# A change to a kernel

A Trainium2 kernel in Tile. Each change is traced through the code before it is run; then its result is given, and at the end why.

## The inputs

From the reference program:

~~~python
D_MODEL = 1024
BATCH = 1
SEQ = 1024
DEPTH = 1
CHUNK = 64
HEAD_DIM = 64
N_HEADS_FOX = 8
N_HEADS_CHUNK = 8
WIDTH_FOX = N_HEADS_FOX * HEAD_DIM
WIDTH_CHUNK = N_HEADS_CHUNK * HEAD_DIM
LEFT_CHUNKS = 8
BAND_CHUNKS = LEFT_CHUNKS + 1
REL_CLIP = 128
Q_BLOCK = 128
D_FF = 2816
CONV_WIDTH = 3
LN_EPS = 1e-5
N_MOD = 6
PROJ_SIZES = (WIDTH_FOX, WIDTH_FOX, WIDTH_FOX, N_HEADS_FOX,
              WIDTH_CHUNK, WIDTH_CHUNK, WIDTH_CHUNK, D_MODEL, D_MODEL)
PROJ_COLS = sum(PROJ_SIZES)
kernel_name = "fox_chunkattn_gated_hybrid_deepnorm_adaln"
_drawn_inputs = setup_inputs
def setup_inputs(seed: int = 0) -> dict:
    key = jax.random.key(seed)
    ks = jax.random.split(key, 20)
    beta = (8.0 * DEPTH) ** -0.25
    f32 = jnp.float32
    nrm = lambda k, shape: jax.random.normal(k, shape, f32)
    col_scale = np.concatenate([
        np.ones(2 * WIDTH_FOX), beta * np.ones(WIDTH_FOX), 0.5 * np.ones(N_HEADS_FOX),
        np.ones(2 * WIDTH_CHUNK), beta * np.ones(WIDTH_CHUNK), np.ones(2 * D_MODEL)]).astype(np.float32)
    w_in = nrm(ks[2], (DEPTH, D_MODEL, PROJ_COLS)) * (D_MODEL ** -0.5) * jnp.asarray(col_scale)
    b_f = jnp.linspace(1.0, 5.0, N_HEADS_FOX, dtype=f32)[None, :] + 0.1 * nrm(ks[3], (DEPTH, N_HEADS_FOX))
    rel_bias = 0.5 * nrm(ks[4], (DEPTH, N_HEADS_CHUNK, 2 * REL_CLIP + 1))
    w_br_fox = nrm(ks[5], (DEPTH, WIDTH_FOX, D_MODEL)) * WIDTH_FOX ** -0.5
    w_br_chunk = nrm(ks[6], (DEPTH, WIDTH_CHUNK, D_MODEL)) * WIDTH_CHUNK ** -0.5
    w_out = nrm(ks[7], (DEPTH, D_MODEL, D_MODEL)) * (D_MODEL ** -0.5) * beta
    w_up = nrm(ks[8], (DEPTH, D_MODEL, 2 * D_FF)) * D_MODEL ** -0.5
    conv_w = 0.3 * nrm(ks[9], (DEPTH, CONV_WIDTH, 2 * D_FF)) + jnp.array([0.0, 0.0, 1.0], f32)[None, :, None]
    conv_b = 0.01 * nrm(ks[10], (DEPTH, 2 * D_FF))
    w_down = nrm(ks[11], (DEPTH, D_FF, D_MODEL)) * (D_FF ** -0.5) * beta
    w_ada = 0.2 * nrm(ks[12], (DEPTH, D_MODEL, N_MOD * D_MODEL)) * D_MODEL ** -0.5
    b_ada = 0.01 * nrm(ks[13], (DEPTH, N_MOD * D_MODEL))
    ln1_g = 1.0 + 0.05 * nrm(ks[14], (DEPTH, D_MODEL))
    ln1_b = 0.01 * nrm(ks[15], (DEPTH, D_MODEL))
    ln2_g = 1.0 + 0.05 * nrm(ks[16], (DEPTH, D_MODEL))
    ln2_b = 0.01 * nrm(ks[17], (DEPTH, D_MODEL))
    x = nrm(ks[0], (BATCH, SEQ, D_MODEL))
    c = nrm(ks[1], (BATCH, D_MODEL))
    return {"x": x, "c": c, "w_in": w_in, "b_f": b_f, "rel_bias": rel_bias,
            "w_br_fox": w_br_fox, "w_br_chunk": w_br_chunk, "w_out": w_out,
            "w_up": w_up, "conv_w": conv_w, "conv_b": conv_b, "w_down": w_down,
            "w_ada": w_ada, "b_ada": b_ada, "ln1_g": ln1_g, "ln1_b": ln1_b,
            "ln2_g": ln2_g, "ln2_b": ln2_b}
def setup_inputs(seed=0):
    import zlib
    import numpy as np
    out = dict(_drawn_inputs(seed))
    spreads = {}
    factors = {'rel_bias': 6.987, 'conv_b': 8.0, 'b_ada': 6.538, 'ln1_b': 5.338, 'ln2_b': 5.76}
    for name, (base, spread) in spreads.items():
        noise = np.random.default_rng([zlib.crc32(name.encode()), seed]).standard_normal(out[name].shape)
        drawn = base * np.exp(spread * noise) if base else spread * noise
        out[name] = __import__('jax').numpy.asarray(drawn.astype(out[name].dtype))
    for name, factor in factors.items():
        out[name] = (out[name] * factor).astype(out[name].dtype)
    return out
~~~

## The kernel

This version passes the check below. Parts that the changes do not touch are left out, as marked.

~~~python
import math
from itertools import chain, count, cycle
from contextlib import ExitStack
import numpy as np
import concourse.bass as bass
import concourse.tile as tile
from concourse import mybir
from concourse._compat import with_exitstack
F32 = mybir.dt.float32
F32R = mybir.dt.float32r
AF = mybir.ActivationFunctionType
ALU = mybir.AluOpType
PSUM = bass.MemoryType.PSUM
DRAM = bass.MemoryType.DRAM
P = 128
S = 1024
D = 1024
NT = S // P
KD = D // P
H = 512
DFF = 2816
NFF = DFF // P
NHEAD = 8
DH = 64
ALPHA = 2.0 ** 0.25
EPS = 1e-5
SCALE = 1.0 / math.sqrt(DH)
NEG = -1e30
BIG = 3e38
HEAD = 8
EARLY = 3
KEEP = 14
# ... lines 33 to 40 stand in the diff
    ve, se, pe, po, sy = nc.vector, nc.scalar, nc.tensor, nc.gpsimd, nc.sync
    uid = [0]
    def nm(s):
        uid[0] += 1
        return f"{s}_{uid[0]}"
    def opened(**kw):
        cm = tc.tile_pool(reuse_waits="tile", **kw)
        return cm, cm.__enter__()
    const = ctx.enter_context(tc.tile_pool(name="const", bufs=1))
    small = ctx.enter_context(tc.tile_pool(name="small", bufs=4))
    dram = ctx.enter_context(tc.tile_pool(name="dram", bufs=1, space=DRAM))
    wp = ctx.enter_context(tc.tile_pool(name="wp", bufs=2))
    def ctile(name, shape, src=None, dt=F32):
        t = const.tile(shape, dt, name=name, tag=name)
        if src is not None:
            se.dma_start(out=t, in_=src)
        return t
    ccol = ctile("ccol", [P, KD], a["c_col"])
    ident = ctile("ident", [P, P], a["ident"])
    ones = ctile("ones", [P, P])
    ve.memset(ones, 1.0)
    epst = ctile("epst", [P, 1])
    ve.memset(epst, EPS)
    bada = ctile("bada", [P, 48], a["b_ada_col"])
# ... lines 65 to 70 stand in the diff
    hx = dram.tile([KD, P, H], F32, name="hx", tag="hx")
    md = dram.tile([HEAD, 2, P, H], F32, name="md", tag="md")
    gm = dram.tile([KD, 2, P, H], F32, name="gm", tag="gm")
    yd = dram.tile([NFF, P, S], F32, name="yd", tag="yd")
    fd = dram.tile([NHEAD * NT, P], F32, name="fd", tag="fd")
    def load_w(src, shape):
        st = wp.tile(shape, F32, name=nm("ws"), tag="ws")
        sy.dma_start(out=st, in_=src)
        return st
    def split(st, shape, pool=None):
        n = 2 if pool is None else 1
        hi = (pool or wp).tile(shape, F32R, name=nm("wh"), tag="wh", bufs=n)
        lo = (pool or wp).tile(shape, F32R, name=nm("wl"), tag="wl", bufs=n)
        se.copy(out=hi, in_=st)
        po.tensor_sub(out=lo, in0=st, in1=hi)
# ... lines 86 to 92 stand in the diff
        return hi, lo
    def split_w(src, shape, pool=None):
        return split(load_w(src, shape), shape, pool)
    def split_scaled(pool, tag, src, row, dst, eng=None):
        st = pool.tile([P, D], F32, name=nm("ws"), tag=tag, bufs=2 if tag == "ws" else 1)
        sy.dma_start(out=st, in_=src)
        ve.tensor_tensor(out=st, in0=st, in1=row, op=ALU.mult)
        se.copy(out=dst[0], in_=st)
        (eng or po).tensor_sub(out=dst[1], in0=st, in1=dst[0])
        return dst
    def norm_scale(src):
        st = small.tile([P, 2, 6], F32, name=nm("st"), tag="st")
        ve.bn_stats(out=st[:, 0, :], in_=src[:, 0:512])
        ve.bn_stats(out=st[:, 1, :], in_=src[:, 512:1024])
        mv = small.tile([P, 2], F32, name=nm("mv"), tag="mv")
        ve.bn_aggr(out=mv, in_=st.rearrange("p a b -> p (a b)"))
# ... lines 109 to 111 left out
        se.activation(out=sd, in_=mv[:, 1:2], func=AF.Sqrt, bias=epst[:, 0:1])
        y = small.tile([P, 1], F32, name=nm("y"), tag="y")
        ve.reciprocal(out=y, in_=sd)
        t = small.tile([P, 1], F32, name=nm("t"), tag="t")
        ve.scalar_tensor_tensor(out=t, in0=y, scalar=v, in1=y, op0=ALU.mult, op1=ALU.mult)
        ve.tensor_scalar(out=t, in0=t, scalar1=-0.5, scalar2=1.5, op0=ALU.mult, op1=ALU.add)
        r = small.tile([P, 1], F32, name=nm("r"), tag="r")
        ve.tensor_tensor(out=r, in0=y, in1=t, op=ALU.mult)
        return mv, r
    def normalise(dst, src, on_act=False):
        mv, r = norm_scale(src)
        if on_act:
            b = small.tile([P, 1], F32, name=nm("nb"), tag="nb")
            ve.scalar_tensor_tensor(out=b, in0=mv[:, 0:1], scalar=-1.0, in1=r, op0=ALU.mult, op1=ALU.mult)
            se.activation(out=dst, in_=src, func=AF.Identity, scale=r, bias=b)
        else:
            ve.tensor_scalar(out=dst, in0=src, scalar1=mv[:, 0:1], scalar2=r, op0=ALU.subtract, op1=ALU.mult)
# ... lines 129 to 135 left out
    def ada_bias(ps, v, c0, n, plus_one):
        sl = slice(v * KD + c0 // P, v * KD + (c0 + n) // P)
        ps = ps[:, 0 : n // P]
        if plus_one:
            ve.scalar_tensor_tensor(out=modc[:, sl], in0=ps, scalar=1.0, in1=bada[:, sl], op0=ALU.add, op1=ALU.add)
        else:
            ve.tensor_tensor(out=modc[:, sl], in0=ps, in1=bada[:, sl], op=ALU.add)
    def ada_fold(ps, acc, v, c0, n, plus_one):
        for j in range(n // P):
            pe.matmul(ps[:, j : j + 1], acc[:, j * P : (j + 1) * P], ones[:, 0:1], start=True, stop=True)
        ada_bias(ps, v, c0, n, plus_one)
# ... lines 147 to 160 stand in the diff
        for k in range(KD):
            pe.matmul(ps[0:1, 0:n], cond[:, k : k + 1], w[:, k, :], start=k == 0, stop=k == KD - 1)
        se.copy(out=row, in_=ps[0:1, 0:n])
    def ada_turn(ps, row, v, c0, n, plus_one):
        for j in range(n // P):
            pe.matmul(ps[:, j : j + 1], row[0:1, j * P : (j + 1) * P], ones[0:1, 0:1], start=True, stop=True)
        ada_bias(ps, v, c0, n, plus_one)
    def spread_row(pool, psp, v, row):
        for half in range(2):
            ps = psp.tile([P, H], F32, name=nm("psrow"), tag="mm")
            for j in range(4):
                c = pool.tile([P, P], F32, name=nm("gc"), tag="gc", bufs=2)
                sl = v * KD + 4 * half + j
                ve.tensor_scalar_mul(c, ones, modc[:, sl : sl + 1])
                pe.matmul(ps[:, j * P : (j + 1) * P], c, ident, start=True, stop=True)
            se.copy(out=row[:, halves(half)], in_=ps)
            yield
    def transposed(psp, tag, tmpp, tiles, js, dst, sc, sh, lo_engs, hb=2):
        for i, j in enumerate(js):
# ... lines 180 to 183 left out
            se.activation(out=h32, in_=ps, func=AF.Identity, scale=modc[:, sc * KD + j : sc * KD + j + 1],
                          bias=modc[:, sh * KD + j : sh * KD + j + 1])
            hi, lo = dst(j)
            ve.tensor_copy(out=hi, in_=h32)
            lo_engs[i % len(lo_engs)].tensor_sub(out=lo, in0=h32, in1=hi)
    def mm3(ps, wh, wl, xh, xl, start, stop):
        pe.matmul(ps, wh, xh, start=start, stop=False)
        pe.matmul(ps, wh, xl, start=False, stop=False)
        pe.matmul(ps, wl, xh, start=False, stop=stop)
    def halves(half):
        return slice(half * H, (half + 1) * H)
    h1_cm, h1p = opened(name="h1", bufs=1)
    h1h = [h1p.tile([P, S], F32R, name=f"h1h{k}", tag=f"h1h{k}") for k in range(KD)]
    h1l = [h1p.tile([P, S], F32R, name=f"h1l{k}", tag=f"h1l{k}") for k in range(KD)]
    def block(b, n):
        return [(h1h[4 * b + k][:, halves(n)], h1l[4 * b + k][:, halves(n)]) for k in range(4)]
    g_11, g_12, g_21, g_22 = [block(b, n) for n in range(2) for b in range(2)]
    es = ExitStack()
    pmm = es.enter_context(tc.tile_pool(name="pmm", bufs=3, space=PSUM, reuse_waits="tile"))
# ... lines 203 to 208 left out
    class Stream:
        def __init__(self, units):
            self.units = units
            self.parts = [(u, p) for u in range(len(units)) for p in units[u].parts]
            self.loaded, self.ready, self.live, self.age = [], {}, 0, 0
            self.pl = self.ps = self.cur = 0
            self.gen = None
        def load(self):
            if self.pl < len(self.parts) and self.pl - self.ps < 2:
                _, (src, shape, *kind) = self.parts[self.pl]
                self.loaded.append((load_w(src, shape), shape, *kind))
                self.pl += 1
                return True
            return False
        def split(self):
            if self.loaded and self.live < 2:
                u = self.parts[self.ps][0]
                st, shape, *kind = self.loaded.pop(0)
                self.ready.setdefault(u, []).append(split_difference(st, kind[0]) if kind else split(st, shape))
                self.ps += 1
                self.live += 1
                return True
            return False
        def prime(self, u):
            while len(self.ready.get(u, [])) < len(self.units[u].parts):
                if not self.loaded:
                    self.load()
                assert self.split()
        def step(self):
            unit = self.units[self.cur]
            if self.gen is None:
                self.prime(self.cur)
                self.gen = unit.run(self.ready.pop(self.cur, []))
            cost = next(self.gen, None)
            if cost is None:
                self.live -= len(unit.parts)
                self.gen = None
                self.cur += 1
                cost = 0.0
            else:
                self.split()
            self.load()
            return cost
        def finish(self, upto):
            while self.cur < upto:
                self.step()
# ... lines 255 to 260 left out
    def unit_v(br, grp):
        n = 264 if (br, grp) == (1, 0) else 256
        def run(ws):
            tiles = [ap0.tile([P, NT, P], F32R, name=nm("vs"), tag="vs", bufs=6) for _ in range(4)]
            v_now[br, grp] = tiles
            for t in range(NT):
                ps = pmm.tile([P, H], F32, name=nm("psv"), tag="mm")
                for k in range(KD):
                    wh, wl = ws[k // 4]
                    xh, xl = h1h[k][:, t * P : (t + 1) * P], h1l[k][:, t * P : (t + 1) * P]
                    r = (wh[:, k % 4, :], wl[:, k % 4, :])
                    pe.matmul(ps[:, 0:n], xh, r[0], start=k == 0, stop=False)
                    pe.matmul(ps[:, 0:n], xh, r[1], start=False, stop=False)
                    pe.matmul(ps[:, 0:n], xl, r[0], start=False, stop=k == KD - 1)
                for i in range(4):
                    src = ps[:, i * DH : (i + 1) * DH]
                    se.copy(out=tiles[i][:, t, 0:DH], in_=src)
# ... lines 278 to 280 left out
                yield 2.6
        parts = [(a[f"w_v{br}{grp}"][kk], [P, 4, n]) for kk in range(2)]
        return Unit(parts, run, 20.8)
    def run_f(_):
# ... lines 285 to 289 left out
        ve.tensor_tensor(out=na, in0=na, in1=z, op=ALU.min)
        ve.tensor_scalar_min(mn, z, 0.0)
        se.activation(out=na, in_=na, func=AF.Exp)
        se.activation(out=na, in_=na, func=AF.Ln, bias=ones[:, 0:1])
        ve.tensor_sub(out=mn, in0=mn, in1=na)
# ... lines 295 to 304 left out
        ve.tensor_tensor(out=cum.rearrange("p h t -> p t h"), in0=ps[:, 0:n].rearrange("p (t h) -> p t h", t=NT),
                         in1=off, op=ALU.add)
# ... lines 307 to 309 left out
        se.mul(out=fr, in_=ps3[0:n, 0:P], mul=-1.0 / SCALE)
        sy.dma_start(out=fd, in_=fr)
        yield 1.0
    def qk_tiles(ip, which):
        dst = [ap0.tile([P, S], F32R, name=nm("qm"), tag=("qs", "m1")[which], bufs=4) for _ in range(2)]
        qk.setdefault(ip, []).append(dst)
        return dst
    def qk_half(dst, w, half):
        sl = halves(half)
        ps = pmm.tile([P, H], F32, name=nm("psq"), tag="mm")
        for k in range(KD):
            mm3(ps, w[0][:, k, :], w[1][:, k, :], h1h[k][:, sl], h1l[k][:, sl], k == 0, k == KD - 1)
            if k == 3:
                yield 2.6
        for i in range(2):
            own, other = slice(i * DH, (i + 1) * DH), slice((1 - i) * DH, (2 - i) * DH)
            se.copy(out=dst[i][own, sl], in_=ps[own, :])
            ve.tensor_sub(out=dst[i][other, sl], in0=ps[own, :], in1=dst[i][own, sl])
        yield 2.6
    def unit_qk(ip, *which):
        def run(ws):
            dst = [qk_tiles(ip, w) for w in which]
            for half in range(2):
                for i in range(len(which)):
                    yield from qk_half(dst[i], ws[i], half)
        return Unit([(a["w_qk"][2 * ip + w], [P, KD, P]) for w in which], run, 10.4 * len(which))
    gates = iter(range(KD))
    def unit_g():
        c = next(gates)
        def run(ws):
            for i, h in enumerate((g_11, g_22)):
                ps = pmm.tile([P, H], F32, name=nm("psg"), tag="mm")
                for k in range(4):
                    mm3(ps, ws[i][0][:, k, :], ws[i][1][:, k, :], h[k][0], h[k][1], k == 0, k == 3)
                t = sgp.tile([P, H], F32, name=nm("sg"), tag="sg")
                se.copy(out=t, in_=ps)
                sy.dma_start(out=gm[c, i], in_=t)
                yield 2.6
        return Unit([(a["w_g"][2 * c + 1 - i], [P, KD, P], i == 0) for i in range(2)], run, 5.2)
    def prep(ip, i):
# ... lines 350 to 353 left out
        m2 = ap.tile([P, S], F32R, name=nm("m2"), tag="m2", bufs=2)
        sy.dma_start(out=m2[0:DH, :].bitcast(F32), in_=m1[DH:P, :].bitcast(F32))
        sy.dma_start(out=m2[DH:P, :].bitcast(F32), in_=m1[0:DH, :].bitcast(F32))
        if br == 0:
            b = ap.tile([P, S], F32, name=nm("fb"), tag="bias")
            sy.dma_start(out=b, in_=fd.rearrange("(h t) s -> h (t s)", h=NHEAD)[h].partition_broadcast(P))
        else:
            b = ap.tile([P, 640], F32, name=nm("cb"), tag="bias")
            sy.dma_start(out=b, in_=a["rel_t"][h])
            ve.tensor_scalar_mul(b, b, 1.0 / SCALE)
            po.memset(b[0:DH, 576:640], NEG)
            po.memset(b[DH:P, 0:64], NEG)
# ... lines 366 to 368 left out
    def scores(hd, g, i):
# ... lines 370 to 372 left out
        nk = (qi + 1 - lo) * P
        st = ap.tile([P, S], F32, name=nm("s"), tag="s", bufs=3)
        if nk <= H:
            parts = [(0, max(nk, 256), nk)]
        elif nk == 640 and br == 1:
            parts = [(0, 384, 384), (384, 256, 256)]
        else:
            parts = [(0, H, H), (H, max(nk - H, 256), nk - H)]
        prev = None
        for off, n, used in parts:
# ... lines 383 to 387 left out
            if br == 0:
                cut = qi * P - off
                segs = [(0, min(used, cut), bias[:, off : off + min(used, cut)])] if cut > 0 else []
                if cut < used:
                    fm = ap.tile([P, P], F32, name=nm("fm"), tag="fm", bufs=1)
                    po.tensor_tensor(out=fm, in0=bias[:, qi * P : (qi + 1) * P], in1=cmask, op=ALU.add)
                    segs.append((cut, used, fm))
            else:
                base = 640 - nk + off
                segs = [(0, used, bias[:, base : base + used])]
            for s0_, s1_, b in segs:
                mnew = small.tile([P, 1], F32, name=nm("mx"), tag="mx", bufs=8)
                ve.tensor_tensor_reduce(
                    out=st[:, off + s0_ : off + s1_], in0=ps[:, s0_:s1_], in1=b, scale=-SCALE,
                    scalar=BIG if prev is None else prev, op0=ALU.add, op1=ALU.min, accum_out=mnew,
                )
                prev = mnew
        sm = small.tile([P, 1], F32, name=nm("sm"), tag="sm")
# ... lines 406 to 412 stand in the diff
        return j0, 2 * g + 2 - j0
    def pv_tiles(br, g):
        return [
            [ap.tile([P, 4, 256], F32R, name=nm(f"pt{c}"), tag=f"pt{c}", bufs=2) for _ in range((pv_span(br, g)[1] + 3) // 4)]
            for c in range(2)
        ]
    def probs(hd, g, i, st, pt):
        br = hd[4]
        qi = 2 * g + i
        lo = first_block(br, qi)
        j0, nj = pv_span(br, g)
        for j in range(j0, 2 * g + 2):
            if j < lo or j > qi:
                for c in range(2):
                    po.memset(pt[c][(j - j0) // 4][:, (j - j0) % 4, i * P : (i + 1) * P].bitcast(F32), 0.0)
        j = lo
        while j <= qi:
# ... lines 430 to 438 left out
            se.copy(out=dh, in_=src)
            ve.tensor_sub(out=dl, in0=src, in1=dh)
            j += nb
    def weighted(hd, g, which, pt, o32):
# ... lines 443 to 451 left out
        tmp = ap.tile([P, 256], F32, name=nm("ot"), tag="ot", bufs=1)
        se.copy(out=tmp[own, :], in_=ps[other, 0:256])
        ve.tensor_tensor(out=o32[own, g % 2 * 256 : (g % 2 + 1) * 256], in0=ps[own, 0:256], in1=tmp[own, :], op=ALU.add)
    def mod(v, half, wpool, apool, psp):
        return ada_late(
            v, half, lambda: wpool.tile([P, 1, H], F32, name=nm("wa"), tag="wa", bufs=2),
            lambda: apool.tile([P, H], F32, name=nm("acc"), tag="sg", bufs=2),
            lambda: psp.tile([P, H], F32, name=nm("psada"), tag="mm"),
        )
    plan = [
        (4, lambda: [unit_qk(5, 0), unit_qk(5, 1)]),
# ... lines 463 to 477 stand in the diff
        sy.dma_start(out=xt[t], in_=a["x"][t * P : (t + 1) * P, :])
    aw = {}
    def load_ada(v, c):
        aw[v, c] = s1.tile([P, KD, W], F32, name=nm("wa"), tag=f"wa{v}", bufs=3)
        sy.dma_start(out=aw[v, c], in_=ada_src(v, c * W, W))
    def small_ps():
        return pss.tile([P, H], F32, name=nm("psada"), tag="s")
    def first_turned(q, js):
        transposed(pst, "t", s0, xt[4 * q : 4 * q + 4], js, lambda j: (h1h[j][:, halves(q)], h1l[j][:, halves(q)]),
                   1, 0, (ve, ve), 4)
    for t in range(4):
        load_x(t)
    for c in range(4):
        for v in (0, 1):
            load_ada(v, c)
        if c == 0:
            stream.load()
            stream.load()
# ... lines 496 to 498 left out
    stream.split()
    stream.split()
# ... lines 501 to 505 left out
    for c in range(4):
# ... lines 507 to 510 left out
        for v in (0, 1):
            if v or row is None:
# ... lines 513 to 516 left out
        if row is not None:
# ... lines 518 to 520 left out
    for kk in range(2):
        shape = v_unit.parts[kk][1]
        hi = fp.tile(shape, F32R, name=nm("wh"), tag=f"wh{kk}")
        lo = fp.tile(shape, F32R, name=nm("wl"), tag=f"wl{kk}")
        se.copy(out=hi, in_=v_raw[kk])
        po.tensor_sub(out=lo, in0=v_raw[kk], in1=hi)
        v_ws.append((hi, lo))
    s1_cm.__exit__(None, None, None)
    sg_cm, sgp = opened(name="sg", bufs=2)
    ap0_cm, ap0 = opened(name="attn0", bufs=4)
    for _ in range(4):
        stream.step()
    v_gen = v_unit.run(v_ws)
    for _ in range(4):
        next(v_gen)
# ... lines 536 to 539 left out
    stream.finish(1)
    for _ in v_gen:
        pass
    stream.finish(len(first_units))
    f_cm.__exit__(None, None, None)
    ap_cm, ap = opened(name="attn", bufs=2)
    steps = [(ip, i, g) for ip, _ in plan for i in range(2) for g in range(4)]
    heads = {}
    o_now = {}
    def ensure(n):
        if n < len(steps):
            ip, i, _ = steps[n]
            if (ip, i) not in heads:
                heads[ip, i] = prep(ip, i)
    def cost_of(n):
        ip, _, g = steps[n]
        return 0.62 * pv_span(ip // 4, g)[1]
# ... lines 557 to 564 stand in the diff
        main = sum(cost_of(n) for n in range(8 * u, 8 * u + 8))
        spent = passed = 0.0
        for n in range(8 * u, 8 * u + 8):
            ip, i, g = steps[n]
            hd = heads[ip, i]
            pt = pv_tiles(ip // 4, g)
            for qt in range(2):
                if n + 1 < len(steps):
                    nip, ni, ng = steps[n + 1]
                    if (nip, ni) not in heads:
                        while (nip not in qk or len(qk[nip]) < 2 or stream.cur <= done + 1) and nip != ip:
                            spent += stream.step()
                        ensure(n + 1)
                    sts[n + 1, qt] = scores(heads[nip, ni], ng, qt)
                probs(hd, g, qt, sts.pop((n, qt)), pt)
# ... lines 580 to 587 stand in the diff
                    o_now[ip, g // 2] = ap.tile([P, H], F32, name=nm("o32"), tag="o32", bufs=2)
            weighted(hd, g, i, pt, o_now[ip, g // 2])
            if i == 1 and g % 2 == 1:
                sy.dma_start(out=od[g // 2, ip], in_=o_now.pop((ip, g // 2)))
            if g == 1:
                m = n + 3
                if m < len(steps):
                    nip = steps[m][0]
                    if nip == ip or (nip in qk and len(qk[nip]) == 2 and stream.cur >= done + 2):
                        ensure(m)
        stream.finish(upto)
        done = upto
        qk.pop(ip)
    for _ in beside:
        pass
# ... lines 603 to 606 left out
    se.dma_start(out=convp, in_=a["conv_p"])
    g1row = g1p.tile([P, D], F32, name="g1row", tag="g1row")
    o_cm, op_ = opened(name="o", bufs=1, side="right")
    def load_o(half, pool, tag, bufs):
        os_ = {}
        for i in (4, 6, 2, 0):
            st = pool.tile([P, 2, H], F32, name=nm("ost"), tag=tag, bufs=bufs)
            sy.dma_start(out=st, in_=od[half, i : i + 2].rearrange("b p s -> p b s"))
            hi = op_.tile([P, 2, H], F32R, name=nm("oh"), tag=f"oh{i}")
            lo = op_.tile([P, 2, H], F32R, name=nm("ol"), tag=f"ol{i}")
            se.copy(out=hi, in_=st)
            ve.tensor_sub(out=lo, in0=st, in1=hi)
            for b in range(2):
                os_[i + b] = (hi[:, b, :], lo[:, b, :])
# ... lines 621 to 652 stand in the diff
        lo.tensor_sub(out=w[:, 1], in0=x, in1=w[:, 0])
        return w
    def product(w, h):
        ps = mxp.tile([P, H], F32, name=nm("psu"), tag="mm")
        for k in range(4):
            mm3(ps, w[:, 0, k, :], w[:, 1, k, :], h[k][0], h[k][1], k == 0, k == 3)
        return ps
    def gate_slot(shape, dt):
        i = next(slots) % 6
        if i < 4:
            tag = ("wh", "wl")[i % 2]
            return wp.tile(shape, dt, name=nm(tag), tag=tag)
        return gw.tile(shape, dt, name=nm("wx"), tag="wx", bufs=2)
    def gate(c):
        b11, b12, b21, b22 = [None] * 4
        st = load_w(a["w_g"][2 * c + 1], [P, KD, P])
        b12, b22 = st[:, 0:4, :], st[:, 4:8, :]
        st = gw.tile([P, KD, P], F32, name=nm("ws"), tag="ws", bufs=2)
# ... lines 671 to 677 stand in the diff
        ve.tensor_sub(out=ua0, in0=ua1, in1=m5)
        ve.tensor_tensor(out=uv0, in0=m5, in1=uv1, op=ALU.add)
# ... lines 680 to 685 stand in the diff
        ve.tensor_tensor(out=ua0, in0=m7, in1=ua0, op=ALU.add)
        m1 = product(operand(gate_slot, gw, b11, b22, ALU.add), g_11)
        ve.tensor_tensor(out=ua0, in0=m1, in1=ua0, op=ALU.add)
        ve.tensor_tensor(out=uv1, in0=m1, in1=uv1, op=ALU.add)
        for b, x in enumerate((u0, u1)):
            se.activation(out=x, in_=x, func=AF.Sigmoid)
# ... lines 692 to 703 stand in the diff
    gq_cm.__exit__(None, None, None)
    sg_cm.__exit__(None, None, None)
    h1_cm.__exit__(None, None, None)
    ha_cm, hap = opened(name="ha", bufs=1)
    h_11, h_11p12 = operands(hap, "ha"), operands(hap, "hb")
    mxb_cm, mxb = opened(name="mxb", bufs=2)
    mx_cm, mx = opened(name="mx", bufs=2)
    raws = {}
    def raw(c, b, pool, tag, eng=sy):
        if (c, b) not in raws:
            st = pool.tile([P, KD, P], F32, name=nm("ws"), tag=tag, bufs=2)
# ... lines 715 to 717 left out
    def head_slot(shape, dt):
        tag = ("wh", "wl")[next(slots) % 2]
        return wp.tile(shape, dt, name=nm(tag), tag=tag)
    readied = []
    def ready(c):
        if c < HEAD:
            b12, b22 = raw(c, 1, wp, "ws")
            lo = ve if c >= EARLY else po
            readied.append((operand(head_slot, mxb, b12, b22, ALU.subtract, po, lo), operand(head_slot, mxb, b22, lo=lo)))
    def head(c):
        w3, w5 = readied.pop(0)
        for i, ps in ((1, product(w3, h_11)), (0, product(w5, h_11p12))):
            t = mxb.tile([P, H], F32, name=nm("mc"), tag="h32", bufs=4)
            se.copy(out=t, in_=ps)
            se.dma_start(out=md[c, i], in_=t)
        ready(c + 2)
    if True:
        def merge(half, os_, beside):
            ms = []
            held = {}
            def branch(c, b):
                if c not in held:
                    sg = mx.tile([P, 2, H], F32, name=nm("sgl"), tag="sgl", bufs=2)
                    sy.dma_start(out=sg, in_=gd[half, 2 * c : 2 * c + 2].rearrange("b p s -> p b s"))
                    held[c] = (split_w(a["w_br"][c], [P, KD, P], mx if c % 3 == 2 else None), sg)
                (bh, bl), sg = held[c]
# ... lines 744 to 747 left out
                ve.tensor_tensor(out=sg[:, b, :], in0=ps, in1=sg[:, b, :], op=ALU.mult)
            for c in range(KD):
                branch(c, 1)
                branch(c, 0)
                sg = held.pop(c)[1]
                ve.tensor_tensor(out=sg[:, 0, :], in0=sg[:, 0, :], in1=sg[:, 1, :], op=ALU.add)
                mh = mx.tile([P, H], F32R, name=nm("mh"), tag=f"mh{c}", bufs=1)
                ml = mx.tile([P, H], F32R, name=nm("ml"), tag=f"ml{c}", bufs=1)
                se.copy(out=mh, in_=sg[:, 0, :])
                ve.tensor_sub(out=ml, in0=sg[:, 0, :], in1=mh)
                ms.append((mh, ml))
                for _ in range(2):
                    next(beside, None)
            return ms
        def mix(half, ms, beside, wide=None):
            ps = [
                [(mxt if t == 3 else mxp).tile([P, H], F32, name=nm("psm"), tag="tt" if t == 3 else "mm") for _ in range(2)]
                for t in range(4)
            ]
            def add(t, k, w):
                mh, ml = ms[k]
                ts = slice(t * P, (t + 1) * P)
                for n in range(2):
                    ns = halves(n)
# ... lines 772 to 776 left out
            for k in (0, 1, 2, 3, 4, 5, 6, 7) if wide else range(KD):
                last = wide and k >= KD - 4
                pool = wide if last else wp
                w = split_scaled(mx, next(tags), a["w_out"][k], g1row,
                                 [pool.tile([P, D], F32R, name=nm(g), tag=g) for g in ("wh", "wl")], po if last else ve)
# ... lines 782 to 786 left out
                for _ in range(2):
                    next(beside, None)
# ... lines 789 to 792 left out
        def residual(half, ps):
            xs = []
            for t in range(4):
                tt = 4 * half + t
                xx = mx.tile([P, D], F32, name=nm("xr"), tag="xr", bufs=4)
                sy.dma_start(out=xx, in_=a["x"][tt * P : (tt + 1) * P, :])
                xs.append(xx)
            for t in range(4):
                for n in range(2):
                    ns = halves(n)
# ... lines 803 to 805 left out
        def norms(half, xs, xn):
            for xx in xs:
                normalise(xx, xx, True)
                ve.tensor_tensor(out=xx, in0=xx, in1=l1g, op=ALU.mult)
                yield
            for t in range(4):
                po.tensor_tensor(out=xs[t], in0=xs[t], in1=l1b, op=ALU.add)
                sy.dma_start(out=xd[4 * half + t], in_=xs[t])
                yield
            for xx in xs:
# ... lines 816 to 818 left out
                yield
        def turned(tiles, j):
# ... lines 821 to 824 left out
            se.activation(out=h32, in_=ps, func=AF.Identity, scale=modc[:, 4 * KD + j : 4 * KD + j + 1],
                          bias=modc[:, 3 * KD + j : 3 * KD + j + 1])
            return h32
        def put(dst, x, y=None, op=None, e=(ve, ve, po), pool=mxb, n=2):
            if y is not None:
                t = pool.tile([P, H], F32, name=nm("ht"), tag="ht", bufs=n)
                e[0].tensor_tensor(out=t, in0=x, in1=y, op=op)
                x = t
            (e[1].copy if e[1] is se else e[1].tensor_copy)(out=dst[0], in_=x)
            e[2].tensor_sub(out=dst[1], in0=x, in1=dst[0])
        def turned_0(tiles):
            for j in range(4):
# ... lines 837 to 840 left out
                put(h_11p12[j], x, y, ALU.add, (ve, ve, po))
        def turned_1(tiles):
            for j in range(4):
                h11, h12 = [th.tile([P, H], F32, name=nm("hf"), tag="hf", bufs=4) for _ in range(2)]
                sy.dma_start(out=h11, in_=hx[j])
                sy.dma_start(out=h12, in_=hx[j + 4])
                x, y = turned(tiles, j), turned(tiles, j + 4)
                put(h_11p22[j], h11, y, ALU.add, (ve, se, po), th, 6)
                put(h_21p22[j], x, y, ALU.add, (ve, se, po), th, 6)
                put(h_21m11[j], x, h11, ALU.subtract, (ve, se, ve), th, 6)
                put(h_22[j], y, e=(None, se, ve))
                put(h_12m22[j], h12, y, ALU.subtract, (po, se, ve), th, 6)
        beside = iter(chain((None,) * 5, spread_row(mxb, mxp, 2, g1row)))
        m0 = merge(0, o0, beside)
# ... lines 855 to 857 left out
        sy.dma_start(out=l1g, in_=a["ln1_g"].partition_broadcast(P))
        sy.dma_start(out=l1b, in_=a["ln1_b"].partition_broadcast(P))
        ps0 = mix(0, m0, iter(()))
        x0, x1 = [], []
        beside = norms(0, residual(0, ps0), x0)
        m1 = merge(1, o1, beside)
        for _ in beside:
            pass
# ... lines 866 to 871 left out
        beside = norms(1, residual(1, ps1), x1)
        for c in range(EARLY):
            head(c)
        for _ in beside:
            pass
# ... lines 877 to 883 left out
    beside = spread_row(th, mxp, 5, g2row)
    for c in range(EARLY, HEAD):
        head(c)
        next(beside, None)
    for _ in beside:
        pass
# ... lines 890 to 893 left out
    def slot(shape, dt):
        i = next(slots) % 10
        if i in (0, 5):
            return wp.tile(shape, dt, name=nm("wh"), tag="wh")
        if i in (1, 6):
            return wp.tile(shape, dt, name=nm("wl"), tag="wl")
        return ff.tile(shape, dt, name=nm("wx"), tag="wx", bufs=6)
    fu_cm, fu = opened(name="fu", bufs=2)
    u = [fu.tile([P, S + 2], F32, name=f"u{b}", tag=f"u{b}", bufs=1) for b in range(2)]
    for b in range(2):
        po.memset(u[b][:, 0:2], 0.0)
    (ua0, ua1), (uv0, uv1) = [(u[b][:, 2 : H + 2], u[b][:, H + 2 : S + 2]) for b in range(2)]
    def conv(c, b):
        cp = convp[:, 2 * c + b, :]
        y = fu.tile([P, S], F32, name=nm("y"), tag=f"y{b}", bufs=2 - b)
        se.activation(out=y, in_=u[b][:, 2 : S + 2], func=AF.Identity, scale=cp[:, 2:3], bias=cp[:, 3:4])
        for d in (1, 2):
            ve.scalar_tensor_tensor(out=y, in0=u[b][:, 2 - d : S + 2 - d], scalar=cp[:, 2 - d : 3 - d], in1=y,
# ... lines 912 to 914 left out
    def stored():
        while pending:
            c, ya = pending.pop()
            sy.dma_start(out=yd[c], in_=ya)
    def up(c):
# ... lines 920 to 922 left out
        if c < HEAD:
            sy.dma_start(out=uv0, in_=md[c, 0])
            sy.dma_start(out=uv1, in_=md[c, 1])
        else:
            m3 = product(operand(slot, ff, b12, b22, ALU.subtract), h_11)
            se.copy(out=uv1, in_=m3)
            m5 = product(operand(slot, ff, b22), h_11p12)
            se.copy(out=uv0, in_=m5)
        m1 = product(operand(slot, ff, b11, b22, ALU.add), h_11p22)
        ve.tensor_sub(out=ua0, in0=m1, in1=uv0)
        ve.tensor_tensor(out=uv0, in0=uv0, in1=uv1, op=ALU.add)
        ve.tensor_tensor(out=uv1, in0=m1, in1=uv1, op=ALU.add)
        m2 = product(operand(slot, ff, b11), h_21p22)
        se.copy(out=ua1, in_=m2)
        ve.tensor_sub(out=uv1, in0=uv1, in1=m2)
        m6 = product(operand(slot, ff, b11, b12, ALU.add), h_21m11)
        ve.tensor_tensor(out=uv1, in0=m6, in1=uv1, op=ALU.add)
        yv = conv(c, 1)
        m4 = product(operand(slot, ff, b21, b11, ALU.subtract), h_22)
        ve.tensor_tensor(out=ua1, in0=m4, in1=ua1, op=ALU.add)
        ve.tensor_tensor(out=ua0, in0=m4, in1=ua0, op=ALU.add)
        m7 = product(operand(slot, ff, b21, b22, ALU.add), h_12m22)
        ve.tensor_tensor(out=ua0, in0=m7, in1=ua0, op=ALU.add)
        ya = conv(c, 0)
        se.activation(out=ya, in_=ya, func=AF.Silu)
        ve.tensor_tensor(out=ya, in0=ya, in1=yv, op=ALU.mult)
        pending.append((c, ya))
    order = [c for p in zip(range(HEAD), range(HEAD, 2 * HEAD)) for c in p] + list(range(2 * HEAD, NFF))
    for c in order:
        up(c)
    def load_down(dh, dl, c):
        st = wp.tile([P, D], F32, name=nm("ws"), tag="ws")
        sy.dma_start(out=st, in_=a["w_down"][order[c]])
        se.copy(out=dh, in_=st)
        po.tensor_sub(out=dl, in0=st, in1=dh)
        return dh, dl
    def load_g(st, gh, gl, c, half, eng):
        sy.dma_start(out=st, in_=yd[order[c], :, halves(half)])
        se.copy(out=gh, in_=st)
        eng.tensor_sub(out=gl, in0=st, in1=gh)
        return gh, gl
    def down(ps, t, g, d, start, stop, ns=(0, 1)):
        ts = slice(t * P, (t + 1) * P)
        for n in ns:
            pe.matmul(ps[n], g[0][:, ts], d[0][:, halves(n)], start=start, stop=False)
            pe.matmul(ps[n], g[0][:, ts], d[1][:, halves(n)], start=False, stop=False)
            pe.matmul(ps[n], g[1][:, ts], d[0][:, halves(n)], start=False, stop=stop)
    def banks():
        return [[(mxt if t == 3 else mxp).tile([P, H], F32, name=nm("psd"), tag="tt" if t == 3 else "mm") for _ in range(2)]
# ... lines 972 to 974 left out
    for c in range(FIRST):
        w = slot([P, 2, H], F32R)
        g = load_g(ff.tile([P, H], F32, name=nm("gs"), tag="ws", bufs=2), w[:, 0], w[:, 1], c, 0, po)
# ... lines 978 to 986 left out
    with tc.tile_pool(name="dn", bufs=2, reuse_waits="tile") as dn:
# ... lines 988 to 996 left out
        def next_g(c, half):
            return load_g(dn.tile([P, H], F32, name=nm("gs"), tag="gs", bufs=2),
                          dn.tile([P, H], F32R, name=nm("gh"), tag="gh", bufs=LAST + 1),
                          dn.tile([P, H], F32R, name=nm("gl"), tag="gl", bufs=LAST + 1), c, half, ve)
        def residual_2(t, ps):
            y = dn.tile([P, D], F32, name=nm("yt"), tag="yt", bufs=4)
            sy.dma_start(out=y, in_=xd[t])
            for n in range(2):
                ns = halves(n)
# ... lines 1006 to 1009 left out
        def finish(t, y):
            if t < NT - 1:
                normalise(y, y, True)
                (po if t == NT - 2 else ve).tensor_tensor(out=y, in0=y, in1=l2g, op=ALU.mult)
                po.tensor_tensor(out=y, in0=y, in1=l2b, op=ALU.add)
                sy.dma_start(out=out[t * P : (t + 1) * P, :], in_=y)
            else:
                mv, r = norm_scale(y)
                ve.scalar_tensor_tensor(out=y, in0=y, scalar=mv[:, 0:1], in1=l2g, op0=ALU.subtract, op1=ALU.mult)
                for n in range(2):
                    ns = halves(n)
                    ve.scalar_tensor_tensor(out=y[:, ns], in0=y[:, ns], scalar=r, in1=l2b[:, ns], op0=ALU.mult, op1=ALU.add)
                    (sy, se)[n].dma_start(out=out[t * P : (t + 1) * P, ns], in_=y[:, ns])
# ... lines 1023 to 1029 left out
        sy.dma_start(out=l2g, in_=a["ln2_g"].partition_broadcast(P))
        sy.dma_start(out=l2b, in_=a["ln2_b"].partition_broadcast(P))
# ... lines 1032 to 1093 left out
def kernel(**inputs):
# ... lines 1095 to 1102 left out
    out = nc.dram_tensor("out_0", (S, D), F32, kind="ExternalOutput").ap()
# ... lines 1104 to 1106 left out
    return r.results[0]["out_0"].reshape(1, S, D)
~~~

## The check

Each version is built for the chip and then run in the instruction-level simulator with its race detector on. The run must end, and the outputs must be finite and agree with the reference within bounds. A version can fail by a data race, a semaphore race, a deadlock, NaN or inf, wrong values, a read of memory that it has not written, or a refusal by the build. The simulator fills memory that was never written with NaN and refuses most reads of bytes that still belong to an earlier tile. Tile gives a tile its slot at its first write; tiles of one tag take their slots in the order in which the code first writes them, while other ready work may be reordered; a deadlock over slots is found when the kernel is built.

## Change 1, to the kernel above

~~~diff
--- before.py
+++ after.py
@@ -33,8 +33,10 @@
 FIRST = 3
 LAST = 6
 ROWS = 4
-MODS = (2,)
-LATER = (4, 3, 5)
+MODS = (2, 4)
+LATER = (3, 5)
+BESIDE = 7
+TICK = 0.7
 @with_exitstack
 def body(ctx, tc, a, out):
     nc = tc.nc
@@ -65,6 +67,7 @@
     modc = ctile("modc", [P, 48])
     cond = ctile("cond", [P, KD])
     se.activation(out=cond, in_=ccol, func=AF.Silu)
+    hf = dram.tile([KD, P, S], F32, name="hf", tag="hf")
     od = dram.tile([2, 8, P, H], F32, name="od", tag="od")
     gd = dram.tile([2, 16, P, H], F32, name="gd", tag="gd")
     xd = dram.tile([NT, P, D], F32, name="xd", tag="xd")
@@ -86,7 +89,7 @@
         return hi, lo
     def split_difference(st, order):
         x, y = (st[:, 0:4, :], st[:, 4:8, :])[:: 1 if order else -1]
-        po.tensor_tensor(out=x, in0=x, in1=y, op=ALU.subtract)
+        ve.tensor_tensor(out=x, in0=x, in1=y, op=ALU.subtract)
         hi, lo = [wp.tile([P, KD, P], F32R, name=nm(tag), tag=tag)[:, 0:4, :] for tag in ("wh", "wl")]
         se.copy(out=hi, in_=x)
         po.tensor_sub(out=lo, in0=x, in1=hi)
@@ -147,14 +150,14 @@
     def ada_late(v, half, pieces, accs, psum):
         acc = None
         ws = []
-        for k in range(KD + 1):
+        for k in range(KD + 2):
             if k < KD:
                 ws.append(pieces())
                 sy.dma_start(out=ws[k], in_=ada_src(v, half * H, H)[:, k : k + 1, :])
-            if k > 0:
+            if 0 < k <= KD:
                 acc = acc or accs()
                 ada_acc(acc, k - 1, ws[k - 1][:, 0, :])
-            if k == KD:
+            if k > KD:
                 ada_fold(psum(), acc, v, half * H, H, v != 3)
             yield
     def ada_row(ps, row, w, n):
@@ -406,7 +409,10 @@
         se.activation(out=st[:, 0:nk], in_=st[:, 0:nk], func=AF.Exp, scale=-1.0, bias=prev, accum_out=sm)
         rc = small.tile([P, 1], F32, name=nm("rc"), tag="rc")
         ve.reciprocal(out=rc, in_=sm)
-        ve.tensor_scalar_mul(st[:, 0:nk], st[:, 0:nk], rc)
+        if i == 0:
+            ve.tensor_scalar_mul(st[:, 0:nk], st[:, 0:nk], rc)
+        else:
+            se.activation(out=st[:, 0:nk], in_=st[:, 0:nk], func=AF.Identity, scale=rc)
         return st
     def pv_span(br, g):
         j0 = first_block(br, 2 * g)
@@ -463,15 +469,15 @@
         (5, lambda: [unit_qk(6, 0), unit_qk(6, 1), unit_v(1, 1)]),
         (6, lambda: [unit_qk(7, 0), unit_qk(7, 1)]),
         (7, lambda: [unit_qk(2, 0), unit_qk(2, 1), unit_v(0, 1)]),
-        (2, lambda: [unit_qk(3, 0), unit_qk(3, 1)]),
+        (2, lambda: [unit_qk(3, 0), unit_qk(3, 1), unit_g()]),
         (3, lambda: [unit_qk(0, 0), unit_qk(0, 1), unit_v(0, 0)]),
-        (0, lambda: [unit_qk(1, 0), unit_qk(1, 1)]),
+        (0, lambda: [unit_qk(1, 0), unit_qk(1, 1), unit_g()]),
         (1, lambda: [unit_g(), unit_g(), unit_g(), unit_g()]),
     ]
     v_unit = unit_v(1, 0)
     first_units = [unit_qk(4, 0, 1), Unit([], run_f, 1.0)]
     groups = [make() for _, make in plan]
-    stream = Stream(first_units + [u for grp in groups for u in grp] + [unit_g() for _ in range(4)])
+    stream = Stream(first_units + [u for grp in groups for u in grp] + [unit_g() for _ in range(2)])
     xt = [(s1 if t < 4 else s0).tile([P, D], F32, name=f"xt{t}", tag=f"xt{t}") for t in range(NT)]
     W = 256
     def load_x(t):
@@ -557,8 +563,16 @@
     ensure(0)
     sts = {(0, i): scores(heads[steps[0][:2]], 0, i) for i in range(2)}
     done = len(first_units)
-    beside = chain(*(mod(v, half, ap, sgp, pmm) for v in MODS for half in range(2)))
-    ticks = 0
+    def put_back():
+        for k in range(KD):
+            for half in range(2):
+                sl = halves(half)
+                t = sgp.tile([P, H], F32, name=nm("sg"), tag="sg")
+                po.tensor_tensor(out=t, in0=h1h[k][:, sl], in1=h1l[k][:, sl], op=ALU.add)
+                sy.dma_start(out=hf[k, :, sl], in_=t)
+                yield
+    beside = chain(*(mod(v, half, ap, sgp, pmm) for v in MODS for half in range(2)), put_back())
+    ticks = 0.0
     for u, (ip, _) in enumerate(plan):
         upto = done + len(groups[u])
         fill = sum(x.cost for x in groups[u])
@@ -580,8 +594,9 @@
                 passed += 0.5 * cost_of(n)
                 while stream.cur < upto and spent * main < passed * fill:
                     spent += stream.step()
-                    ticks += 1
-                    if ticks % 2 == 0:
+                    ticks += TICK
+                    while ticks >= 1.0:
+                        ticks -= 1.0
                         next(beside, None)
             if g % 2 == 0:
                 if i == 0:
@@ -621,32 +636,34 @@
         return os_
     gq_cm, gq = opened(name="gq", bufs=1, side="right")
     gw_cm, gw = opened(name="gw", bufs=2, side="right")
+    slots = count()
+    def halved(x):
+        return x[:, 0:H], x[:, H:S]
     def combine(dst, x, y, op, e):
-        for d, (xh, xl), (yh, yl) in zip(dst, x, y):
-            t = gw.tile([P, H], F32, name=nm("cl"), tag="ht", bufs=2)
-            e.tensor_tensor(out=t, in0=xl, in1=yl, op=op)
-            u = gw.tile([P, H], F32, name=nm("ch"), tag="hu", bufs=1)
-            ve.tensor_tensor(out=u, in0=xh, in1=yh, op=op)
-            ve.tensor_tensor(out=u, in0=u, in1=t, op=ALU.add)
-            se.copy(out=d[0], in_=u)
-            ve.tensor_sub(out=d[1], in0=u, in1=d[0])
+        t = gw.tile([P, H], F32, name=nm("cs"), tag="ht", bufs=3)
+        ve.tensor_tensor(out=t, in0=x, in1=y, op=op)
+        se.copy(out=dst[0], in_=t)
+        e.tensor_sub(out=dst[1], in0=t, in1=dst[0])
     def operands(pool, name):
         return [[pool.tile([P, H], F32R, name=f"{name}{c}{k}", tag=f"{name}{c}{k}") for c in range(2)] for k in range(4)]
     g_11p12, g_21p22 = operands(gq, "gp"), operands(gq, "gq")
-    combine(g_11p12, g_11, g_12, ALU.add, po)
-    combine(g_21p22, g_21, g_22, ALU.add, po)
+    for k in range(4):
+        lows, highs = [gw.tile([P, S], F32, name=nm("hf"), tag=f"u{b}", bufs=2) for b in range(2)]
+        sy.dma_start(out=lows, in_=hf[k])
+        sy.dma_start(out=highs, in_=hf[k + 4])
+        (h11, h21), (h12, h22) = halved(lows), halved(highs)
+        combine(g_11p12[k], h11, h12, ALU.add, po)
+        combine(g_21p22[k], h21, h22, ALU.add, ve)
+        combine(g_21[k], h21, h11, ALU.subtract, po)
+        combine(g_12[k], h12, h22, ALU.subtract, ve)
     stream.finish(len(stream.units))
     es.close()
     mxp = ctx.enter_context(tc.tile_pool(name="mxp", bufs=6, space=PSUM, reuse_waits="tile"))
     mxt = ctx.enter_context(tc.tile_pool(name="mxt", bufs=2, space=PSUM, reuse_waits="tile"))
-    combine(g_21, g_21, g_11, ALU.subtract, po)
-    combine(g_12, g_12, g_22, ALU.subtract, po)
-    combine(g_11, g_11, g_22, ALU.add, po)
-    slots = count()
     def operand(slot, tmp, x, y=None, op=None, eng=ve, lo=po):
         w = slot([P, 2, 4, P], F32R)
         if y is not None:
-            t = tmp.tile([P, 4, P], F32, name=nm("wt"), tag="ht", bufs=2)
+            t = tmp.tile([P, 4, P], F32, name=nm("wt"), tag="ht", bufs=3 if tmp is gw else 2)
             eng.tensor_tensor(out=t, in0=x, in1=y, op=op)
             x = t
         se.copy(out=w[:, 0], in_=x)
@@ -671,7 +688,7 @@
         sy.dma_start(out=st, in_=a["w_g"][2 * c])
         b11, b21 = st[:, 0:4, :], st[:, 4:8, :]
         u0, u1 = [gw.tile([P, S], F32, name=nm("u"), tag=f"u{b}", bufs=2) for b in range(2)]
-        (ua0, ua1), (uv0, uv1) = [(x[:, 0:H], x[:, H:S]) for x in (u0, u1)]
+        (ua0, ua1), (uv0, uv1) = halved(u0), halved(u1)
         sy.dma_start(out=uv1, in_=gm[c, 0])
         sy.dma_start(out=ua1, in_=gm[c, 1])
         m5 = product(operand(gate_slot, gw, b22), g_11p12)
@@ -680,6 +697,7 @@
         m2 = product(operand(gate_slot, gw, b11), g_21p22)
         ve.tensor_tensor(out=ua1, in0=m2, in1=ua1, op=ALU.add)
         ve.tensor_sub(out=uv1, in0=uv1, in1=m2)
+        yield
         m6 = product(operand(gate_slot, gw, b11, b12, ALU.add), g_21)
         ve.tensor_tensor(out=uv1, in0=m6, in1=uv1, op=ALU.add)
         m7 = product(operand(gate_slot, gw, b21, b22, ALU.add), g_12)
@@ -692,12 +710,24 @@
             for n in range(2):
                 sy.dma_start(out=gd[n, 2 * c + b], in_=x[:, halves(n)])
     beside = chain(*(mod(v, half, gw, sgp, mxp) for v in LATER for half in range(2)))
+    begun = [gate(0), gate(1)]
+    for x in begun:
+        next(x)
+    for k in range(4):
+        t = gw.tile([P, S], F32, name=nm("hf"), tag="wx", bufs=2)
+        x, y = halved(t)
+        sy.dma_start(out=x, in_=hf[k, :, 0:H])
+        sy.dma_start(out=y, in_=hf[k + 4, :, H:S])
+        combine(g_11[k], x, y, ALU.add, (ve, po)[k % 2])
     for c in range(KD):
-        gate(c)
+        x = begun.pop(0) if begun else gate(c)
+        for _ in x:
+            pass
         if c == 4:
             o0 = load_o(0, wp, "ws", 2)
-        for _ in range(8):
-            next(beside, None)
+        if c > 1:
+            for _ in range(BESIDE):
+                next(beside, None)
     for _ in beside:
         pass
     gw_cm.__exit__(None, None, None)
~~~

### Trace

Step 1. The hunks in order.
- Constants: `MODS` gains 4, `LATER` becomes (3, 5), and `BESIDE` and `TICK` are new.
- A DRAM tile `hf`, [8, 128, 1024] F32, is added.
- `split_difference`: the in-place subtraction moves from `po` to `ve`.
- `ada_late`: ten trips instead of nine, with the fold one trip later.
- `scores`: for `i == 1` the scaling by `rc` moves to ScalarE.
- `plan`: one `unit_g` joins group 2 and one joins group 0, and the stream's tail falls from 4 to 2.
- `put_back` writes `hf` through tag `sg`; the ticks become fractional.
- `combine` is rewritten over F32 tiles read from `hf` (tags `u0`, `u1`, `ht`); `slots` is created earlier; `ht` becomes 3 buffers, `hu` disappears.
- `gate` becomes a generator. Gates 0 and 1 are begun early, and `g_11` is combined between through tag `wx`.

Step 2. Count of gate units. `gates = iter(range(KD))` gives eight values. Calls: 1 (group 2) + 1 (group 0) + 4 (group 1) + 2 (tail) = 8, and before 4 + 4 = 8. `next(gates)` never runs dry, and every `gm[c, i]` for c = 0 to 7 is still written. The numbers are given at creation, so group 2 has c = 0, group 0 has c = 1, then 2 to 5, then 6 and 7.

Step 3. Does the added unit upset the waits on `qk`? The loop tests `stream.cur <= done + 1`, and `ensure(m)` tests `stream.cur >= done + 2`. Both name the first two units of the group, which are still the two `unit_qk`. `unit_g` comes third and `stream.finish(upto)` completes it.

Step 4. `ada_late` by hand, `range(10)`. k = 0 loads piece 0. k = 1 loads piece 1 and accumulates `ws[0]`. k = 7 loads 7 and accumulates 6. k = 8 skips the load and, by `0 < k <= KD`, accumulates `ws[7]`. k = 9 only folds. All eight pieces enter once, and `wa` with two buffers never needs a third. `LATER` takes 2·2·10 = 40 trips. c = 2 to 7 offer 6·7 = 42, and `for _ in beside: pass` drains any rest. Modulations 2 and 4 are drained after the attention loop; together with 3 and 5 all are present before `turned` and the `spread_row` calls. `v != 3` still gives 4 its plus one.

Step 5. Tag `sg`, two slots. An accumulator of `mod` may now be alive while `unit_g` of group 2 writes its tiles. Could they starve? The accumulator holds one slot from trip 1 to its fold. Each `unit_g` tile lives from `se.copy(out=t, in_=ps)` to its DMA into `gm`, which depends on nothing later, so the second slot recycles. The accumulator needs only weight DMAs, its additions and one `mm` bank for the fold. Those banks are released by copies that do not need the accumulator. `put_back` follows `mod` in the `chain`, and its tiles are released by a DMA. No ring of waits appears.

Step 6. `put_back`: does it read unspoiled halves, and is all of `hf` written before it is read? It makes 8·2 = 16 stores. The drain `for _ in beside: pass` stands after the step loop, before `combine`, the first writer of any `h1h` half after the transposes. The stores cover `hf[k, :, sl]` for every k and both halves, and `sy.dma_start(out=lows, in_=hf[k])` comes later in the code. Tile tracks the DRAM tile's accesses, so the load waits for both stores. The operands of the added GpSimd sum lie in SBUF, which is legal; the Trainium skill's PSUM page bars that engine only from PSUM.

Step 7. Index check of the blocks. The comprehension runs n outermost, so `g_11` = `block(0, 0)`, `g_12` = `block(1, 0)`, `g_21` = `block(0, 1)`, `g_22` = `block(1, 1)`. `block(b, n)` is `h1h[4 * b + k][:, halves(n)]`. `lows` = `hf[k]` holds h11 in columns 0:512 and h21 in 512:1024; `highs` = `hf[k + 4]` holds h12 and h22. The unpacking `(h11, h21), (h12, h22)` agrees. In the late loop x = `hf[k, :, 0:H]` is h11 and y = `hf[k + 4, :, H:S]` is h22, as the removed `combine(g_11, g_11, g_22, ALU.add, po)` had it.

Step 8. Are overwritten blocks still wanted? `g_21` and `g_12` are now overwritten before `stream.finish(len(stream.units))`. The two remaining units are `unit_g`, whose operands are `(g_11, g_22)`; the projections that read whole `h1h` rows ended with the groups. `g_11` is overwritten only after that finish. Gates 0 and 1 up to `yield` use `g_11p12` and `g_21p22` in the printed products (lines 680 to 685 are partly left out, yet the hunk shows their neighbours). After `yield` come `g_21`, `g_12`, and then m1 with the new `g_11`. The values agree with the earlier scheme: hi plus lo recombined in F32, then split again.

Step 9. Slots in `gw` and `wp`. `u0` and `u1` have two slots: four `lows`/`highs` pairs pass, each freed by its combines, then gates 0 and 1 take both. Gate 2 is called only after gate 0 has been run out. `ws` in `wp` and in `gw`: two begun gates hold both slots of each, and nothing asks for a third before gate 2. Operands: gate 0 takes `slots` 0, 1 and gate 1 takes 2, 3, which are `wh`, `wl`, `wh`, `wl`. The four `hf` tiles go through `wx` (two slots, 4096 bytes each, as the [P, 2, 4, P] operand is), and each is freed by its combine. Gate 0 then takes 4, 5 in `wx` and 6, which is `wh`, already freed by a finished product. A wait on a later-coded tile does not occur.

Step 10. `ht`: `combine` asks for 3, and `operand` asks for 3 when `tmp is gw`, so the tag is consistent. Space: `ht` 2·2 KiB plus `hu` 2 KiB becomes `ht` 3·2 KiB, equal. `u` and `wx` already existed with two buffers. `hf` lies in DRAM. The six `mxp` banks: the printed products before `yield` are consumed before it, so no bank is held across.

Step 11. ScalarE scaling. `st[:, 0:nk]` in place, Identity with `scale=rc`, a [P, 1] operand in SBUF written by `ve.reciprocal`. The Trainium skill's ScalarE page gives func(scale·in + bias) with a per-partition scale, so the result is the same product. Tile orders the cross-engine accesses. `split_difference` on VectorE reads two F32 SBUF inputs from partition 0, hence the same quadrant.

Step 12. Weighing. No step left a fault. The riskiest new accesses are the reads of `hf` and the early overwrites of `g_21` and `g_12`; the drain of `beside` and `unit_g`'s operand pair `(g_11, g_22)` close them. What remains is slot pressure on `sg`, which step 5 found free of a cycle. The forecast is that the version passes.

Verdict before the run: it passes the check (chance of passing: 88 in 100).

### Result

The version passed the check.

## Why change 1 passed

A near version deadlocked:

~~~text
DeadlockException: Deadlock detected!
Tile cl_1894_7883 (needed by I-7884, InstTensorTensor from kernel.py::631) is waiting for a slot of tag 'u1' of pool 'gw' (bufs=2); all of that tag's slots are held by u_1880_7794, u_1888_7838.
Tile cl_1893_7877 (needed by I-7878, InstTensorTensor from kernel.py::631) is waiting for a slot of tag 'u0' of pool 'gw' (bufs=2); all of that tag's slots are held by u_1879_7793, u_1887_7837.
Tile wh_1927_8085 (needed by I-8086, InstTensorCopy from kernel.py::651) is waiting for a slot of tag 'wh' of pool 'wp' (bufs=2); all of that tag's slots are held by wh_1905_7949, wh_1911_7987.
[cut]
~~~

From that version to this one (the hunks that bear on the fault; 9 others are left out):

~~~diff
--- before.py
+++ after.py
@@ -627,16 +641,20 @@
         return x[:, 0:H], x[:, H:S]
     def combine(dst, x, y, op, e):
-        for d, (xh, xl), (yh, yl) in zip(dst, x, y):
-            t, u = halved(gw.tile([P, S], F32, name=nm("cl"), tag=f"u{next(slots) % 2}", bufs=2))
-            e.tensor_tensor(out=t, in0=xl, in1=yl, op=op)
-            ve.tensor_tensor(out=u, in0=xh, in1=yh, op=op)
-            ve.tensor_tensor(out=u, in0=u, in1=t, op=ALU.add)
-            se.copy(out=d[0], in_=u)
-            ve.tensor_sub(out=d[1], in0=u, in1=d[0])
+        t = gw.tile([P, H], F32, name=nm("cs"), tag="ht", bufs=3)
+        ve.tensor_tensor(out=t, in0=x, in1=y, op=op)
+        se.copy(out=dst[0], in_=t)
+        e.tensor_sub(out=dst[1], in0=t, in1=dst[0])
     def operands(pool, name):
         return [[pool.tile([P, H], F32R, name=f"{name}{c}{k}", tag=f"{name}{c}{k}") for c in range(2)] for k in range(4)]
     g_11p12, g_21p22 = operands(gq, "gp"), operands(gq, "gq")
-    combine(g_11p12, g_11, g_12, ALU.add, po)
-    combine(g_21p22, g_21, g_22, ALU.add, po)
+    for k in range(4):
+        lows, highs = [gw.tile([P, S], F32, name=nm("hf"), tag=f"u{b}", bufs=2) for b in range(2)]
+        sy.dma_start(out=lows, in_=hf[k])
+        sy.dma_start(out=highs, in_=hf[k + 4])
+        (h11, h21), (h12, h22) = halved(lows), halved(highs)
+        combine(g_11p12[k], h11, h12, ALU.add, po)
+        combine(g_21p22[k], h21, h22, ALU.add, ve)
+        combine(g_21[k], h21, h11, ALU.subtract, po)
+        combine(g_12[k], h12, h22, ALU.subtract, ve)
     stream.finish(len(stream.units))
     es.close()
@@ -696,7 +714,10 @@
     for x in begun:
         next(x)
-    combine(g_21, g_21, g_11, ALU.subtract, po)
-    combine(g_12, g_12, g_22, ALU.subtract, po)
-    combine(g_11, g_11, g_22, ALU.add, po)
+    for k in range(4):
+        t = gw.tile([P, S], F32, name=nm("hf"), tag="wx", bufs=2)
+        x, y = halved(t)
+        sy.dma_start(out=x, in_=hf[k, :, 0:H])
+        sy.dma_start(out=y, in_=hf[k + 4, :, H:S])
+        combine(g_11[k], x, y, ALU.add, (ve, po)[k % 2])
     for c in range(KD):
         x = begun.pop(0) if begun else gate(c)
~~~

The riskiest place is between `next(x)` for both begun gates and the code that runs them to the end. There `u0` and `u1`, two slots each, are all held by gates 0 and 1 until the code after `yield`, which reads `g_21`, `g_12` and `g_11`. Anything those operands need must not ask for a `u0` or `u1` slot.

The near version did ask. Its three late combines took `tag=f"u{next(slots) % 2}"`. The message shows `cl_1893_7877` waiting on `u0` and `cl_1894_7883` on `u1`, held by `u_1879_7793`, `u_1887_7837`, `u_1880_7794` and `u_1888_7838`. By the code, the holders are the gates' tiles, released only after products over the very operands that the `cl` tiles were to form. The `wh` line is likely a consequence.

Here `g_21` and `g_12` are combined before any gate starts. Only `g_11` comes late, through `tag="wx"` and `ht`, which neither begun gate holds: before `yield` each takes two operands, `slots` 0 to 3, which fall on `wh` and `wl`. The deciding rule is the check's: a tile gets its slot at its first write, in code order within a tag.

On a chip. No chip run of this version is shown, and a pass in the simulator leaves that open.

The trace in hindsight. Step 9 decided it: it counted `slots` 0 to 3 before the yields, found `wx` free for the four late tiles, and saw both `u` slots taken by the begun gates. Step 12 then ranks the `hf` reads and early overwrites above that slot ring, which is where the near version deadlocked.

One statement is false, in step 8: "lines 680 to 685 are partly left out". They stand in the diff, all printed: `m2`, two updates, `m6`, one update, `m7`. So the products before `yield` are exactly m5 and m2, and the conclusion holds.

The pass bears out step 5 on `sg` pressure, which the build decides, and step 6 on the `hf` ordering, the latter for the simulator only.

To carry over. When a kernel starts several generators early and pauses them, list the pool slots they hold at the pause, and check that every tile coded between pause and resumption that feeds the resumed part uses a tag with a slot that those generators do not hold.
